# A change to a kernel

A Trainium2 kernel in Tile. Each change is traced through the code before it is run; then its result is given, and at the end why.

## The inputs

From the reference program:

~~~python
D_MODEL = 1024
BATCH = 1
SEQ = 256
DEPTH = 4
N_MIXERS = 3
PLE_DIM = 256
D_FF = 4 * D_MODEL
EPS = 1e-6
NEG_INF = -1e30
S5_GROUP = 16
S5_GROUPS = D_MODEL // S5_GROUP
S5_STATE = 64
S5_CHUNK = 128
FOX_HEADS = 16
FOX_HEAD_DIM = D_MODEL // FOX_HEADS
FOX_IN = 3 * D_MODEL + FOX_HEADS
Q_BLOCK = 128
GLA_HEADS = 4
GLA_KD = D_MODEL // 2
GLA_VD = D_MODEL
GLA_DK = GLA_KD // GLA_HEADS
GLA_DV = GLA_VD // GLA_HEADS
GLA_RANK = 16
GLA_GATE_NORM = 16.0
GLA_CHUNK = 64
GLA_IN = 2 * GLA_KD + 2 * GLA_VD + GLA_RANK
N_A = (DEPTH + 2) // 3
N_B = (DEPTH + 1) // 3
N_C = DEPTH // 3
kernel_name = "hybrid_s5_fox_gla_trunk"
_drawn_inputs = setup_inputs
def setup_inputs(seed: int = 0) -> dict:
    key = jax.random.key(seed)
    ks = iter(jax.random.split(key, 40))
    f32 = jnp.float32
    def nrm(shape, scale):
        return jax.random.normal(next(ks), shape, f32) * scale
    def gain(shape):
        return 1.0 + nrm(shape, 0.02)
    D = D_MODEL
    inputs = {}
    inputs['x'] = nrm((BATCH, SEQ, D), 1.0)
    inputs['p'] = nrm((DEPTH, BATCH, SEQ, PLE_DIM), 1.0)
    inputs['norm_mix'] = gain((DEPTH, D))
    inputs['norm_mlp'] = gain((DEPTH, D))
    inputs['norm_ple'] = gain((DEPTH, D))
    inputs['s5_w_in'] = nrm((N_A, D, D), D ** -0.5)
    inputs['s5_lam_re'] = -0.5 + nrm((N_A, S5_GROUPS, S5_STATE), 0.01)
    inputs['s5_lam_im'] = (math.pi * jnp.arange(S5_STATE, dtype=f32))[None, None, :] + nrm((N_A, S5_GROUPS, S5_STATE), 0.01)
    inputs['s5_log_dt'] = jax.random.uniform(next(ks), (N_A, S5_GROUPS), f32, minval=math.log(1e-3), maxval=math.log(1e-1))
    inputs['s5_b_re'] = nrm((N_A, S5_GROUPS, S5_STATE, S5_GROUP), (2 * S5_GROUP) ** -0.5)
    inputs['s5_b_im'] = nrm((N_A, S5_GROUPS, S5_STATE, S5_GROUP), (2 * S5_GROUP) ** -0.5)
    inputs['s5_c_re'] = nrm((N_A, S5_GROUPS, S5_GROUP, S5_STATE), (S5_STATE) ** -0.5)
    inputs['s5_c_im'] = nrm((N_A, S5_GROUPS, S5_GROUP, S5_STATE), (S5_STATE) ** -0.5)
    inputs['s5_d'] = nrm((N_A, D), 1.0)
    inputs['s5_w_glu'] = nrm((N_A, D, 2 * D), D ** -0.5)
    inputs['s5_w_out'] = nrm((N_A, D, D), D ** -0.5)
    inputs['fox_w_in'] = nrm((N_B, D, FOX_IN), D ** -0.5)
    inputs['fox_b_f'] = jax.random.uniform(next(ks), (N_B, FOX_HEADS), f32, minval=1.0, maxval=5.0)
    inputs['fox_w_out'] = nrm((N_B, D, D), D ** -0.5)
    inputs['gla_w_in'] = nrm((N_C, D, GLA_IN), D ** -0.5)
    inputs['gla_w_g2'] = nrm((N_C, GLA_RANK, GLA_KD), GLA_RANK ** -0.5)
    inputs['gla_b_g'] = nrm((N_C, GLA_KD), 0.1)
    inputs['gla_norm'] = gain((N_C, GLA_VD))
    inputs['gla_w_out'] = nrm((N_C, GLA_VD, D), GLA_VD ** -0.5)
    inputs['mlp_w1'] = nrm((DEPTH, D, D_FF), D ** -0.5)
    inputs['mlp_w2'] = nrm((DEPTH, D_FF, D), D_FF ** -0.5)
    inputs['ple_proj'] = nrm((DEPTH, PLE_DIM, D), PLE_DIM ** -0.5)
    inputs['ple_gate'] = nrm((DEPTH, D, D), D ** -0.5)
    inputs['final_norm'] = gain((D,))
    return inputs
def setup_inputs(seed=0):
    import zlib
    import numpy as np
    out = dict(_drawn_inputs(seed))
    spreads = {}
    factors = {'norm_mix': 3.358,
     'norm_ple': 8.0,
     's5_lam_re': 8.0,
     'gla_b_g': 4.121,
     'gla_norm': 8.0,
     'final_norm': 2.745}
    for name, (base, spread) in spreads.items():
        noise = np.random.default_rng([zlib.crc32(name.encode()), seed]).standard_normal(out[name].shape)
        drawn = base * np.exp(spread * noise) if base else spread * noise
        out[name] = __import__('jax').numpy.asarray(drawn.astype(out[name].dtype))
    for name, factor in factors.items():
        out[name] = (out[name] * factor).astype(out[name].dtype)
    return out
~~~

## The kernel

This version passes the check below. Parts that the changes do not touch are left out, as marked.

~~~python
import math
from contextlib import contextmanager, nullcontext
import concourse.bass as bass
import concourse.tile as tile
from concourse import mybir
from concourse.masks import make_identity
from concourse._compat import with_exitstack
F32 = mybir.dt.float32
F32R = mybir.dt.float32r
BF16 = mybir.dt.bfloat16
AF = mybir.ActivationFunctionType
ALU = mybir.AluOpType
AX = mybir.AxisListType
PSUM = bass.MemoryType.PSUM
T, D, FF, DEPTH = 256, 1024, 4096, 4
# ... lines 16 to 22 stand in the diff
s2 p0 p1 t1 g1 f3 x3 q3 p2 e2 y2 p3 d3 s3 a0 t2 g2 l2 d4 b0 l3 d5 a1 e3 l4 d6 b1 l5 d7 y3 a2 l6 t3 b2 l7 g3 a3 b3"""
MLP = "f0 f1 f2 s00 f3 s10 s20 s30 s01 s11 f4 s21 f5 s31 f6 s40 f7 s50 s60 s70 s41 s51 s61 s71"
def _turn():
    import numpy as np
    left, parts = 2.0 * math.pi, []
    for bits in (12, 12, 24):
        m, e = math.frexp(left)
        c = math.ldexp(round(m * 2 ** bits), e - bits)
        parts.append(float(np.float32(c)))
        left -= parts[-1]
    return parts
# ... lines 34 to 40 left out
class Trunk:
    def __init__(self, ctx, tc, A):
# ... lines 43 to 48 left out
        self.dram = pool("dram", bufs=1, space=bass.MemoryType.DRAM)
# ... lines 50 to 54 left out
        P = 128
        const = lambda name, shape, dt=F32: self.const.tile(shape, dt, name=name)
        self.lam = self.s5_load(0)
        self.gains = const("gains", [P, 3 * DEPTH + 1, 8])
        nc.sync.dma_start(self.gains, A["gains"])
        self.HH = [const(f"h{k}", [P, 2, T]) for k in range(4)]
        self.H = [self.HH[k // 2][:, k % 2] for k in range(8)]
        for k in range(4):
            if k == 2:
                self.raw0 = self.half(A["s5_w_in"][0], 0)
            nc.sync.dma_start(self.HH[k], A["xT"][k * 256:(k + 1) * 256, :].rearrange("(k p) t -> p k t", p=P))
        self.ident = const("ident", [P, P])
        make_identity(nc, self.ident)
        self.mhalf = const("mhalf", [P, 1])
        nc.gpsimd.memset(self.mhalf, -0.5)
        self.mean = const("mean", [P, 1])
        nc.gpsimd.memset(self.mean, 1.0 / D)
        self.ones = const("ones", [P, P])
        nc.gpsimd.memset(self.ones, 1.0)
        self.blk = const("blk", [P, 2])
        nc.gpsimd.affine_select(self.blk[:, 0:1], self.ones[:, :1], [[0, 1]], ALU.is_ge, 0.0, base=63, channel_multiplier=-1)
        nc.gpsimd.affine_select(self.blk[:, 1:2], self.ones[:, :1], [[0, 1]], ALU.is_ge, 0.0, base=-64, channel_multiplier=1)
        self.nblk = const("nblk", [P, 2])
        nc.scalar.mul(self.nblk, self.blk, -1.0)
        self.eye16 = const("eye16", [P, 16])
        eyes = const("eyes", [P, 64])
        nc.vector.tensor_tensor(eyes, self.ident[:, 0:64], self.ident[:, 64:128], ALU.add)
        nc.vector.tensor_tensor(eyes[:, 0:32], eyes[:, 0:32], eyes[:, 32:64], ALU.add)
        nc.vector.tensor_tensor(self.eye16, eyes[:, 0:16], eyes[:, 16:32], ALU.add)
        self.zero = const("zero", [1, 512], BF16)
        nc.gpsimd.memset(self.zero, 0.0)
        self.halfpi = const("halfpi", [P, 1])
        nc.gpsimd.memset(self.halfpi, math.pi / 2)
        self.tms = [const(f"tm{i}", [P, 8, 4, 16]) for i in range(3)]
# ... lines 89 to 91 left out
    def in_order(self, *engines):
        traced = self.nc.cur_bb.bb.instructions
        before = traced[-1]
        yield
        start = next(k for k in reversed(range(len(traced))) if traced[k] is before) + 1
        for e in engines:
            last = None
            for i in [i for i in traced[start:] if i.engine == e]:
                if last is not None:
                    self.tc.add_manual_dep(i, last.name, mybir.DependencyInfo(mybir.DependencyClass.NoSync, mybir.DependencyReason.DATA), reason="in_order")
                last = i
    def masks(self):
        nc, P = self.nc, 128
        const = lambda name, shape, dt=F32: self.const.tile(shape, dt, name=name)
        self.far = const("far", [P, T])
        self.tc.keep_in_program_order(nc.gpsimd.memset(self.far, 0.0))
        nc.gpsimd.affine_select(self.far, self.far, [[-1, T]], ALU.is_ge, 1e30, base=128, channel_multiplier=1)
        self.causal = const("causal", [P, 4, 64], mybir.dt.int8)
# ... lines 110 to 113 left out
    def t2(self, name, shape=(128, 512), dt=F32, tag="s2"):
        return self.sc.tile(list(shape), dt, name=name, tag=tag, bufs=BUFS[tag])
    def a2(self, name, shape=(128, 512), dt=F32):
        return self.t2(name, shape, dt, "a2")
    def g2(self, name, shape=(128, 512), dt=F32):
        return self.t2(name, shape, dt, "g2")
    def f2(self, name, shape=(128, 2, T), dt=F32):
        return self.t2(name, shape, dt, "s2")
    def t4(self, name, shape=(128, 1024), dt=F32, tag="m4"):
        return self.sc.tile(list(shape), dt, name=name, tag=tag, bufs=BUFS[tag])
    def small(self, name, shape, dt=F32, bufs=2):
        return self.sm.tile(list(shape), dt, name=name, bufs=bufs)
    def psum(self, shape=(128, 512), tag="wk"):
        return self.pp.tile(list(shape), F32, name=tag, tag=tag, bufs=BUFS[tag])
    def ktiles(self, name, n=8, tag="x4"):
        return [self.t4(name, (128, 2, 2, T), F32R, tag) for _ in range(n // 2)]
    def raw(self, src, nk, nc_):
        raw = self.wp.tile([128, nk, nc_], F32, name="raw", tag="raw", bufs=BUFS["raw"])
        with self.tc.issue_after(self.raw_after.ins) if self.raw_after else nullcontext():
            self.last_unit = self.nc.sync.dma_start(raw, src.rearrange("(k p) n -> p k n", p=128))
        return raw
    def parts(self, raw, scale=None):
        nc = self.nc
        hi, lo = (self.wp.tile(list(raw.shape), F32R, name=n, tag=t, bufs=BUFS[t]) for n, t in (("whi", "wh"), ("wlo", "wl")))
        if scale is None:
            nc.scalar.copy(hi, raw)
            with self.tc.issue_after(self.lo_after[0].ins) if self.lo_after else nullcontext():
                self.last_lo = nc.vector.tensor_tensor(lo, raw, hi.bitcast(F32), ALU.subtract)
        else:
            nc.scalar.mul(hi, raw, scale)
            nc.vector.scalar_tensor_tensor(lo, raw, scale, hi.bitcast(F32), ALU.mult, ALU.subtract)
        return hi, lo
    def unit(self, src, nk, nc_, scale=None):
        return self.parts(self.raw(src, nk, nc_), scale)
    def units(self, w, nk, cb, scale=None):
        for k in range(0, nk, UK):
            yield k, self.unit(w[k * 128:(k + UK) * 128, cb * 512:(cb + 1) * 512], UK, 512, scale)
    def col(self, ps, x, hi, lo, first, last):
        mm = self.nc.tensor.matmul
        mm(ps, hi, x[:, 0], start=first, stop=False, skip_group_check=True)
        mm(ps, hi, x[:, 1], start=False, stop=False, skip_group_check=True)
        self.last_mm = mm(ps, lo, x[:, 0], start=False, stop=last, skip_group_check=True)
    def dense(self, x, w, evac, cbs=(0, 1), scale=None, mid=None, tags=("acc", "acc")):
        nk = 2 * len(x)
        i = 0
        for cb in cbs:
            ps = [self.psum((128, 2, T), tags[cb % 2]) for _ in range(2)]
            for k0, (hi, lo) in self.units(w, nk, cb, scale):
# ... lines 162 to 167 left out
    def pairs(self, ps, x, hi, lo, k, first, last):
        for n in range(4):
            s = slice(n * 128, (n + 1) * 128)
# ... lines 171 to 173 left out
    def wide(self, ps, x, hi, lo, k, first, last):
        mm = self.nc.tensor.matmul
        for n in range(4):
            s = slice(n * 128, (n + 1) * 128)
            v = [x[(k + i) // 2][:, (k + i) % 2] for i in range(UK)]
            for i in range(UK):
                mm(ps[n], hi[:, i, s], v[i], start=first and i == 0, stop=False, skip_group_check=True)
            for i in range(UK):
                self.last_mm = mm(ps[n][:, 0], lo[:, i, s], v[i][:, 0], start=False, stop=last and i == UK - 1, skip_group_check=True)
    def banks(self, tags):
        return [self.psum((128, 2, T), t) for t in tags]
    def summed(self, dst, ps):
        for i, p in enumerate(ps):
            self.nc.scalar.copy(dst[:, i], p[:, 1])
            self.nc.vector.tensor_tensor(dst[:, i], p[:, 0], dst[:, i], ALU.add)
        return dst
    def rows(self, x, w, cb, evac):
        mm = self.nc.tensor.matmul
        nk = 2 * len(x)
        ps = [self.psum(tag="acc") for _ in range(2)]
        for k0, (hi, lo) in self.units(w, nk, cb):
            for half in range(2):
                t = slice(half * 128, (half + 1) * 128)
# ... lines 197 to 213 left out
        ps = self.psum((128, 4, 128), tag)
# ... lines 215 to 236 left out
    def squares(self):
        nc = self.nc
        acc = None
        for k in range(4):
# ... lines 241 to 244 left out
            else:
                acc = sq
# ... lines 247 to 250 left out
        ps = self.psum((128, 2))
# ... lines 252 to 255 left out
    def inverse_root(self, ps, power=-0.5):
# ... lines 257 to 266 left out
        ps = self.psum((128, T))
# ... lines 268 to 379 left out
        ps = self.psum((16, T))
# ... lines 381 to 384 left out
    def fox(self, l):
        nc, A = self.nc, self.A
        NH, HD = 16, 64
# ... lines 388 to 399 left out
        cf = self.a2("cf", (NH, 2, T))
# ... lines 401 to 441 left out
        for cb in range(2):
# ... lines 443 to 445 left out
            for quad in range(2):
                hs = list(range(quad * 4, quad * 4 + 4))
                parts = [(0, hs), (1, hs[:2]), (1, hs[2:])]
# ... lines 449 to 451 left out
                po = self.psum((128, 2, T), "po")
# ... lines 453 to 457 left out
    def gla(self, l):
        nc, A = self.nc, self.A
        NH, DK, DV = 4, 128, 256
# ... lines 461 to 486 left out
        nc.scalar.activation(kd, last, AF.Exp, scale=1.0 / 16.0)
# ... lines 488 to 516 left out
        state = [self.a2("state", (128, 2, DV)) for b in range(2)]
        os = [[None, None], [None, None]]
        att = []
        for half in range(2):
# ... lines 521 to 529 left out
            att.append(at)
        for half in range(2):
            at = att[half]
            for b in range(2):
                po = self.psum((128, 2, DV))
                for c in range(2):
                    cs = slice(c * 64, (c + 1) * 64)
                    ts = slice(half * 128 + c * 64, half * 128 + (c + 1) * 64)
                    first = half == 0 and c == 0
                    final = half == 1 and c == 1
                    for hh in range(2):
                        h = 2 * b + hh
                        nc.tensor.matmul(po[cs, hh, :], at[cs, h, :], v[half][b][cs, hh * DV:(hh + 1) * DV], start=True, stop=first)
                        if not first:
                            nc.tensor.matmul(po[cs, hh, :], e1[:, h, ts], state[b][:, hh, :], start=False, stop=True)
                    if final:
                        continue
                    pu = self.psum((128, 2, DV))
# ... lines 548 to 551 left out
                    if first:
                        nc.vector.tensor_copy(state[b], pu)
                    else:
                        for hh in range(2):
                            nc.vector.scalar_tensor_tensor(state[b][:, hh, :], state[b][:, hh, :], kd[:, 2 * b + hh, 2 * half + c],
                                                           pu[:, hh, :], ALU.mult, ALU.add)
                ss = self.small("oss", [128, 2])
                for hh in range(2):
                    junk = self.sc.tile([128, DV], BF16, name="junk", tag="junk", bufs=1)
                    nc.scalar.activation(junk, po[:, hh, :], AF.Square, accum_out=ss[:, hh:hh + 1])
                nc.gpsimd.tensor_scalar(ss, ss, 1.0 / DV, EPS, ALU.mult, ALU.add)
                nc.gpsimd.tensor_tensor(ss, ss, self.mhalf.broadcast_to([128, 2]), ALU.pow)
                o = self.t2("o", (128, 2, DV))
                for hh in range(2):
                    nc.vector.scalar_tensor_tensor(o[:, hh, :], po[:, hh, :], ss[:, hh:hh + 1], gn[:, b, hh * DV:(hh + 1) * DV], ALU.mult, ALU.mult)
                os[half][b] = o.rearrange("p h d -> p (h d)")
        oT = self.ktiles("o")
        for b in range(2):
            def gate(half, ps):
                nc.scalar.activation(sr[:, half], ps, AF.Silu, scale=rows[:, half:half + 1])
            sr = self.t4("silu", (128, 2, 512), tag="c4")
# ... lines 573 to 577 left out
    def two(self, dst, a, b, c, d, op, tmp):
        V = self.nc.vector
        V.tensor_tensor(dst, a, b, ALU.mult)
        V.tensor_tensor(tmp, c, d, ALU.mult)
        V.tensor_tensor(dst, dst, tmp, op)
# ... lines 583 to 586 left out
    def s5_scalars(self, j, late=False):
        nc = self.nc
        V = nc.vector
        lam = self.lam if self.lam is not None else self.s5_load(j)
# ... lines 591 to 593 left out
        (nc.sync if late else nc.gpsimd).dma_start(sd, self.A["s5_dT"][j])
        new = lambda name: self.small(name, [128, 32], bufs=1)
        tt = V.tensor_tensor
# ... lines 597 to 605 left out
        V.tensor_scalar(k, th, 1.0 / (2.0 * math.pi), magic, ALU.mult, ALU.add)
        V.tensor_scalar(k, k, magic, None, ALU.subtract)
        for c in TURN:
            V.tensor_scalar(t, k, c, None, ALU.mult)
            tt(th, th, t, ALU.subtract)
        sh, ch, sn, cs = new("sh"), new("ch"), new("sn"), new("cs")
        yield
        nc.scalar.activation(sh, th, AF.Sin, scale=0.5)
        V.tensor_scalar(t, th, -1.0, None, ALU.mult)
        yield
        tt(t, t, th, ALU.min)
        nc.scalar.activation(ch, t, AF.Sin, scale=0.5, bias=self.halfpi)
        yield
        tt(sn, sh, ch, ALU.mult)
        V.tensor_scalar(sn, sn, 2.0, None, ALU.mult)
        tt(cs, sh, sh, ALU.mult)
        V.tensor_scalar(cs, cs, -2.0, 1.0, ALU.mult, ALU.add)
# ... lines 623 to 626 left out
        def cmul(dst, x, y, *shape):
            dims = "abc"[:len(shape)]
            tmp = [prod[:, i, :math.prod(shape)].rearrange(f"x ({' '.join(dims)}) -> x {' '.join(dims)}", **dict(zip(dims[1:], shape[1:]))) for i in range(2)]
            self.two(dst[0], x[0], y[0], x[1], y[1], ALU.subtract, tmp[0])
            self.two(dst[1], x[0], y[1], x[1], y[0], ALU.add, tmp[1])
# ... lines 632 to 637 left out
        yield
        if not late:
            self.tab = self.s5_table(j, F)
# ... lines 641 to 643 left out
        tt(den, den, t, ALU.add)
        nc.vector.reciprocal(den, den)
        V.tensor_scalar(nr, are, -1.0, None, ALU.add)
        G = self.small("cpow", [128, 4, 2, 5, 8], bufs=1)
        blocks = lambda x: x.rearrange("x (b p) -> x b p", b=4)
        g = lambda m: (G[:, :, 0, m, :], G[:, :, 1, m, :])
        gs = lambda a, b: tuple(G[:, :, i, a:b, :].rearrange("x b m p -> x m b p") for i in range(2))
        self.two(cre, nr, lr, aim, li, ALU.add, t)
        tt(g(0)[0], blocks(cre), blocks(den), ALU.mult)
        self.two(cim, aim, lr, nr, li, ALU.subtract, t)
        tt(g(0)[1], blocks(cim), blocks(den), ALU.mult)
        yield
        a1, a2 = (tuple(blocks(x) for x in power(m)) for m in (1, 2))
        cmul(g(1), g(0), a1, 4, 8)
        yield
        cmul(gs(2, 4), gs(0, 2), tuple(x.unsqueeze(1).broadcast_to([128, 2, 4, 8]) for x in a2), 2, 4, 8)
        cmul(g(4), g(2), a2, 4, 8)
        yield
        F1, by_pair = self.small("F1", [128, 2, 32, 8], bufs=1), self.small("F8", [128, 32, 2, 8], bufs=1)
        F8 = by_pair.rearrange("x p i k -> x i p k")
        ri = lambda f: (f[:, 0], f[:, 1]) if f is F1 else (f[:, 1], f[:, 0])
        c2, s2 = new("c2"), new("s2x")
        V.tensor_scalar(t, sn, -2.0, None, ALU.mult)
        tt(c2, t, sn, ALU.mult)
        V.tensor_scalar(c2, c2, 1.0, None, ALU.add)
        tt(s2, t, cs, ALU.mult)
        V.tensor_scalar(s2, s2, -1.0, None, ALU.mult)
        V.tensor_scalar(t, s2, -2.0, None, ALU.mult)
        tt(t, t, s2, ALU.mult)
        V.tensor_scalar(F1[:, 0, :, 0], t, 1.0, None, ALU.add)
        V.tensor_scalar(t, s2, 2.0, None, ALU.mult)
        tt(F1[:, 1, :, 0], t, c2, ALU.mult)
        at = lambda f, a, b: tuple(x[:, :, a:b] for x in ri(f))
        rep = lambda f, a, n: tuple(x[:, :, a:a + 1].broadcast_to([128, 32, n]) for x in ri(f))
        for m in (1, 2, 4):
            yield
# ... lines 680 to 682 left out
        for x, y in zip(ri(F8), ri(F1)):
            V.tensor_copy(x[:, :, 1], y[:, :, 7])
        yield
        cmul(at(F8, 2, 3), at(F8, 1, 2), at(F8, 1, 2), 32, 1)
        cmul(at(F8, 3, 5), at(F8, 1, 3), rep(F8, 2, 2), 32, 2)
        yield
        cmul(at(F8, 5, 8), at(F8, 1, 4), rep(F8, 4, 3), 32, 3)
        d = self.small("dd", [128, 8, 16], bufs=1)
        self.tc.keep_in_program_order(V.tensor_tensor(d, self.eye16.unsqueeze(1).broadcast_to([128, 8, 16]), sd.unsqueeze(2).broadcast_to([128, 8, 16]), ALU.mult))
        r4 = new("r4")
        tt(r4, mag, mag, ALU.mult)
        tt(r4, r4, r4, ALU.mult)
        q = dict(cpow=G, powers=F, r4=r4, F1=F1, F8=by_pair, d=d)
        return q
    def s5_table(self, j, F):
        nc = self.nc
        ps = self.psum((128, 2, 128), "mk")
        nc.tensor.matmul(ps.rearrange("p i x -> p (i x)"), self.zero[:, 0:128], self.zero[:, 0:256], start=True, stop=True)
        for i in range(2):
            nc.tensor.transpose(ps[:, i, :], F[:, i].rearrange("x s p -> x (s p)"), self.ident)
# ... lines 703 to 712 stand in the diff
        for i in range(2):
# ... lines 714 to 721 stand in the diff
        nc, v = self.nc, self.ident.rearrange("x (s p) -> x p s", p=32)[:, b * 8:(b + 1) * 8]
        nc.scalar.copy(self.pick.rearrange("x p (c s) -> x p c s", s=4), v.unsqueeze(2).broadcast_to([128, 8, 16, 4]))
# ... lines 724 to 735 stand in the diff
        return bc
    def s5_in(self, b, bT, cf, ahead=False):
# ... lines 738 to 756 stand in the diff
        ps = slice(b * 8, b * 8 + 8)
        rot = self.t4("rot", (128, 8, 2, 64), tag="c4" if ahead else "m4")
        other = self.scratch((8, 2, 64))
        F1 = [q["F1"][:, i, ps, :].unsqueeze(2).broadcast_to([128, 8, 16, 8]) for i in range(2)]
        F8 = q["F8"][:, ps].rearrange("x p i a -> x p (i a)").unsqueeze(3).broadcast_to([128, 8, 16, 8])
        for t, f in zip((rot, other), F1):
            nc.vector.tensor_tensor(t.rearrange("x p i (a b) -> x p (i a) b", b=8), f, F8, ALU.mult)
        yield
        nc.vector.tensor_tensor(rot[:, :, 0], rot[:, :, 0], other[:, :, 1], ALU.add)
        nc.vector.tensor_tensor(rot[:, :, 1], rot[:, :, 1], other[:, :, 0], ALU.subtract)
        return self.keep(b, 1, rot, ahead)
    def scratch(self, shape):
        return self.sc.tile([128, *shape], F32, name="scratch", tag="win", bufs=BUFS["win"])
    def s5_way_out(self, q, b, bc, ahead=False):
        nc = self.nc
        ps = slice(b * 8, b * 8 + 8)
        Q = self.sc.tile([128, 2, 5, 8, 16], F32, name="qo", tag="qo", bufs=BUFS["qo"])
        other = self.scratch((2, 5, 8, 16))
        pw = q["cpow"][:, b].rearrange("x i m p -> x (i m) p").unsqueeze(3).broadcast_to([128, 10, 8, 16])
        for i, t in enumerate((Q, other)):
            nc.vector.tensor_tensor(t.rearrange("x i m p c -> x (i m) p c"), bc[:, 2 + i].unsqueeze(1).broadcast_to([128, 10, 8, 16]), pw, ALU.mult)
        yield
        f, g = (t.rearrange("x i m p c -> x i (m p c)") for t in (Q, other))
        nc.vector.tensor_tensor(f[:, 0], f[:, 0], g[:, 1], ALU.subtract)
        nc.vector.tensor_tensor(f[:, 1], f[:, 1], g[:, 0], ALU.add)
        qo = [Q[:, i] for i in range(2)]
        out = [self.keep(b, 2, qo[i][:, 1:5], ahead, i * 512) for i in range(2)]
        yield
        bx = self.t2("bx", (128, 2, 8, 2, 16), tag="bx")
        for g in range(2):
            nc.scalar.activation(bx[:, 0, :, g, :], bc[:, 0], AF.Identity, scale=self.blk[:, g:g + 1])
            nc.scalar.activation(bx[:, 1, :, g, :], bc[:, 1], AF.Identity, scale=self.nblk[:, g:g + 1])
        dd = q["d"][:, 2 * b:2 * b + 2]
        return out, qo, bx, dd
    def s5_inside(self, b, out, qo, bx, dd, ahead=False):
        nc = self.nc
        pk = self.psum((128, 2, 4, 16), "mk")
        rows = [slice(32 * r, 32 * r + 32) for r in range(4)]
        for h in range(2):
            for i in range(2):
                for r in range(4):
                    p = 2 * r + h
                    nc.tensor.matmul(pk[rows[r], h], bx[:, i, p].rearrange("x g c -> x (g c)"), qo[i][:, 0:4, p, :],
                                     start=h == i == 0, stop=False, skip_group_check=True)
        for r in range(4):
            nc.tensor.matmul(pk[rows[r], :, 0, :], self.ident[rows[r], rows[r]], dd[rows[r]], start=False, stop=True, skip_group_check=True)
        kk = self.t2("kk", (128, 2, 64))
        nc.scalar.copy(kk, pk.rearrange("x h l c -> x h (l c)"))
        if not ahead and b == 0:
            self.lags = self.dram.tile([4, 32, 512], F32, name="lags")
# ... lines 807 to 811 left out
    def s5_lags(self, b, kk, queues):
        tm = self.tms[b % len(self.tms)]
        v = tm.rearrange("(x s) p i c -> x s p (i c)", s=4)
# ... lines 815 to 818 left out
        return tm
    def flat(self, t):
        dims = " ".join("abcde"[:len(t.shape) - 1])
        return t.rearrange(f"x {dims} -> x ({dims})")
    def flat2(self, t):
        return t.rearrange("x i p n -> x i (p n)")
    def keep(self, b, i, t, ahead, at=0):
        if ahead:
            f = self.flat(t)
            self.nc.gpsimd.dma_start(self.kept[0][b, i, 0:f.shape[0], at:at + f.shape[1]], f)
        return t
    def s5_inputs(self, u):
        U = self.t2("U", (128, 8, 64))
# ... lines 832 to 857 stand in the diff
        return R, P, W
    def s5_turned(self, R, P, W, rot, split):
        V = self.nc.vector
        s, c = rot[:, :, 0], rot[:, :, 1]
        V.memset(P[:, :, :, 0:1], 0.0)
        r, c, s = R[:, :, :, 0:63], c[:, :, 0:63], s[:, :, 0:63]
        V.tensor_tensor(P[:, :, :, 1:64], r, c.unsqueeze(1).broadcast_to([128, 2, 8, 63]), ALU.mult)
        if split:
            V.memset(W[:, :, :, 0:1], 0.0)
            V.tensor_tensor(W[:, 0, :, 1:64], r[:, 1], s, ALU.mult)
            V.scalar_tensor_tensor(W[:, 1, :, 1:64], r[:, 0], -1.0, s, ALU.mult, ALU.mult)
            return [[P[:, i], W[:, i]] for i in range(2)]
        w = W[:, :, :, 1:64]
        V.tensor_tensor(w, r, s.unsqueeze(1).broadcast_to([128, 2, 8, 63]), ALU.mult)
# ... lines 872 to 892 stand in the diff
        for i in range(4):
            self.nc.tensor.transpose(pg[:, :, i::4], G[:, i].rearrange("x p c -> x (p c)"), self.ident)
        self.nc.scalar.copy(hi, pg)
        return pg
    def s5_ahead(self, l):
        j = l // 3
        q = yield from self.s5_scalars(j, late=True)
        self.kept = self.dram.tile([4, 4, 128, 1024], F32, name="kept"), q["r4"]
        yield
        yield
        tab = self.s5_table(j, q["powers"])
        made = self.s5_fetch_in(j, 0), self.s5_fetch_powers(tab, 0), self.s5_fetch_out(j, 0)
        yield
        parts = None
        for b in range(4):
            bT, cf, bc = made
            yield
            yield from self.s5_rot(q, b, ahead=True)
            yield
            if parts:
                self.s5_inside(b - 1, *parts, ahead=True)
            yield from self.s5_in(b, bT, cf, ahead=True)
            yield
            parts = yield from self.s5_way_out(q, b, bc, ahead=True)
            if b < 3:
                made = self.s5_fetch_in(j, b + 1), self.s5_fetch_powers(tab, b + 1), self.s5_fetch_out(j, b + 1)
        yield
        yield
        self.s5_inside(3, *parts, ahead=True)
    def s5(self, l):
# ... lines 923 to 929 left out
        for b, sg in enumerate(self.sg):
# ... lines 931 to 934 left out
            self.dense(gT, A["s5_w_glu"][l // 3], left, (b,), tags=("acc", "wk"))
        self.lo_after, self.raw_after = [], None
        self.out_proj(m, A["s5_w_out"][l // 3])
    def s5_start(self, l):
        nc, A = self.nc, self.A
        j = l // 3
        first = self.kept is None
        w_in, w_glu = A["s5_w_in"][j], A["s5_w_glu"][j]
        v = {}
        us, parts, rots, ins, outs, xs, states, Gs, units, bcs, bTs = ({} for _ in range(11))
        gT = []
        q = {}
        def fetch(b, i, shape, tag):
            t = self.t4("kept", shape, tag=tag)
            f = self.flat(t)
            self.tc.keep_in_program_order(nc.gpsimd.dma_start(f, self.kept[0][b, i, :, :f.shape[1]]))
            return t
        def decay(b):
            d0 = self.t2("decay", (128, 8, 64))
            nc.scalar.copy(d0, (q["r4"] if first else self.kept[1])[:, b * 8:(b + 1) * 8].unsqueeze(2).broadcast_to([128, 8, 64]))
# ... lines 955 to 958 left out
        def w(i, between=None):
            with self.tc.issue_after(v["mm"].ins) if "mm" in v else nullcontext():
                product(i, between)
        def product(i, between):
            b, i = i // 2, i % 2
            if i == 0:
                us[b] = self.psum((128, 2, T), "acc")
            ps = us[b]
            raw = units.pop(("h", 2 * b + i))
            for n in range(2):
                c = slice(n * 128, (n + 1) * 128)
                for k in range(4):
                    self.last_mm = nc.tensor.matmul(ps[:, n], raw[:, k, c], x[4 * i + k], start=i == k == n == 0, stop=i == 1 and k == 3, skip_group_check=True)
                if n == 0 and between:
                    between()
        def u(b):
            t = self.t2("u", (128, 2, 4, 64))
            last = nc.vector.tensor_tensor(t.rearrange("x k s j -> x k j s"), us[b].rearrange("x k (j s) -> x k j s", s=4),
                                           v["r"].rearrange("x (j s) -> x j s", s=4).unsqueeze(1).broadcast_to([128, 2, 64, 4]), ALU.mult)
            us[b] = self.s5_inputs(t.rearrange("x k s j -> x k (s j)"))
            return last
        def c(_):
            for k in range(8):
                nc.scalar.activation(x[k], self.H[k], AF.Identity, scale=self.gains[:, l, k:k + 1])
            v["sq"] = self.squares()
        def n(_):
            v["ms"] = self.mean_squares(v["sq"])
        def z(i):
            if i == 0:
                v["rows"] = self.inverse_root(v["ms"])
            else:
                v["r"] = self.rstd(v["rows"])
        def f(b):
# ... lines 992 to 998 stand in the diff
                rots[b] = fetch(b, 1, (128, 8, 2, 64), "m4"), decay(b)
        def j_(b):
            bcs[b] = self.s5_fetch_out(j, b, self.tc.keep_in_program_order)
        def q_(b):
            t = fetch(b, 2, (128, 2, 4, 8, 16), "m4")
            outs[b] = [t[:, i] for i in range(2)], self.s5_lags(b, self.kept[0][b, 3, 0:32, 0:512].rearrange("x (p f) -> x p f", p=8), (nc.gpsimd,))
        def r(b):
            rots[b] = drain(self.s5_rot(q, b) if b else rot), decay(b)
        def i(b):
            ins[b] = drain(self.s5_in(b, *parts[b]))
        def o(b):
            outs[b] = drain(self.s5_way_out(q, b, bcs[b]))
# ... lines 1011 to 1017 stand in the diff
            states[b] = self.s5_turned(*states[b], rots[b][0], first)
        def y(b):
            Gs[b] = self.s5_outputs(us[b], states[b], *outs[b])
        def t(b):
            gT.extend([] if gT else self.ktiles("g"))
            Gs[b] = self.s5_turn_over(Gs[b], gT[b][:, :, 0])
        def g(b):
            hi, lo = gT[b][:, :, 0], gT[b][:, :, 1]
            v["last"] = nc.vector.tensor_tensor(lo, Gs[b], hi.bitcast(F32), ALU.subtract)
        def P(cb):
# ... lines 1028 to 1032 left out
            v["praws"].append(self.raw(A["ple_proj"][l][:, cb * 512:(cb + 1) * 512], UK, 512))
        def p(_):
# ... lines 1035 to 1037 left out
        def ahead(i):
            with nullcontext() if first else self.tc.issue_after(self.last_gelu.ins):
                units[i % 2, i // 2] = self.parts(units[i % 2, i // 2])
        def gate(cb, b):
            if b == 0:
                v[cb] = self.banks(("acc", "wk") if cb else ("acc", "acc"))
            self.pairs(v[cb], gT, *units.pop((cb, b)), 2 * b, b == 0, b == 3)
            if b == 3:
                sg = [self.f2("sg") for _ in range(2)]
                for d, ps in zip(sg, v[cb]):
                    nc.scalar.activation(d, ps, AF.Sigmoid)
                self.sg.append(sg)
        steps = dict(D=D, w=w, u=u, c=c, n=n, z=z, f=f, j=j_, q=q_, r=r, i=i, o=o, k=k, x=x_, s=s, e=e, y=y, t=t, g=g, P=P, p=p, d=d, l=ahead, a=lambda b: gate(0, b),
# ... lines 1051 to 1056 left out
        x = [self.t4("x", (128, 4, T), tag="x4") for _ in range(2)]
        x = [x[k // 4][:, k % 4] for k in range(8)]
        if first:
# ... lines 1060 to 1062 left out
            scalars, v["ms"] = self.s5_scalars(j), self.psum((128, 2))
            def scaled(k):
                for i in range(2 * k, 2 * k + 2):
                    nc.scalar.activation(x[i], self.H[i], AF.Identity, scale=self.gains[:, l, i:i + 1])
# ... lines 1067 to 1069 left out
            def mean(k, sq):
                for i in range(2):
                    for half in range(2):
                        nc.tensor.matmul(v["ms"][:, half:half + 1], sq[:, i, half * 128:(half + 1) * 128], self.mean, start=k == i == half == 0,
                                         stop=k == 3 and i == 1, skip_group_check=True)
            with self.in_order(mybir.EngineType.Activation, mybir.EngineType.PE):
                warm = self.psum((128, 128), "po")
                def busy(n):
                    for _ in range(n):
# ... lines 1079 to 1089 left out
                def between():
# ... lines 1091 to 1093 left out
                    sq.append(scaled(3))
# ... lines 1095 to 1102 left out
                with self.in_order(mybir.EngineType.DVE):
                    z(1)
                    rot = self.s5_rot(q, 0)
                    next(rot)
                    f(0)
                    v["mm"] = self.last_mm
                    v["u"] = u(0)
            run("f1 j1")
        def rest():
            with self.tc.issue_after(v["u"].ins) if first else nullcontext():
                return run(FIRST if first else LATER)
        return rest
    def final(self, out):
        nc = self.nc
        gain = self.t4("gain", (128, 8, 128))
        for k in range(8):
            nc.gpsimd.tensor_scalar(gain[:, k], self.ident, self.gains[:, 3 * DEPTH, k:k + 1], None, ALU.mult)
        ms = self.psum((128, 2))
        hT = [[self.psum((128, 4, 128), tag) for tag in tags] for tags in (("acc", "acc"), ("po", "mk"))]
        sq = [self.t4("sq", (128, 4, T), tag="c4") for _ in range(2)]
        halves = [slice(half * 128, (half + 1) * 128) for half in range(2)]
        def turn(k):
            for half, t in enumerate(halves):
                nc.tensor.matmul(hT[k // 4][half][:, k % 4], self.H[k][:, t], gain[:, k], start=True, stop=True)
        def mean(x, first, last):
            for half, t in enumerate(halves):
                self.last_mm = nc.tensor.matmul(ms[:, half:half + 1], x[:, t], self.mean, start=first and half == 0, stop=last, skip_group_check=True)
        for k in range(4):
            nc.scalar.activation(sq[0][:, k], self.H[k], AF.Square)
        nc.vector.tensor_tensor(sq[0][:, 0:2], sq[0][:, 0:2], sq[0][:, 2:4], ALU.add)
        with self.tc.issue_after(self.last_mm.ins):
# ... lines 1134 to 1139 left out
        for k in range(4, 8, 2):
            with self.tc.issue_after(self.last_mm.ins):
                for i in range(2):
                    mean(sq[1][:, k + i - 4], False, k + i == 7)
            with self.tc.issue_after(self.last_mm.ins):
# ... lines 1145 to 1147 left out
        for half in range(2):
            o = self.t4("fin", (128, 2, 512))
            for c in range(2):
# ... lines 1151 to 1153 left out
                else:
                    nc.scalar.activation(v, ps, AF.Identity, scale=r[:, half:half + 1])
            nc.sync.dma_start(out[half * 128:(half + 1) * 128, :], o.rearrange("t c f -> t (c f)"))
@with_exitstack
def trunk_kernel(ctx, tc, A, out, plan=None):
    t = Trunk(ctx, tc, A)
    if plan is None:
        plan = [(k, l) for l in range(DEPTH) for k in (("s5", "fox", "gla")[l % 3], "mlp", "ple")]
    for i, (kind, l) in enumerate(plan):
        if kind == "s5" and t.ahead is not None:
            for _ in t.ahead:
# ... lines 1165 to 1171 left out
def layout(inputs):
    import numpy as np
    a = {k: np.asarray(v) for k, v in inputs.items()}
    o = {k: a[k] for k in ("mlp_w1", "mlp_w2", "ple_proj", "ple_gate", "s5_w_in", "s5_w_out")}
    o["xT"] = a["x"][0].T
    gains = np.concatenate([a["norm_mix"], a["norm_mlp"], a["norm_ple"], a["final_norm"][None]])
    o["gains"] = gains.reshape(3 * DEPTH + 1, 8, 128).transpose(2, 0, 1)
    o["pT"] = a["p"][:, 0].transpose(0, 2, 1)
    for k in ("fox_w_in", "fox_w_out", "gla_w_in", "gla_w_g2", "gla_norm", "gla_w_out"):
        o[k] = a[k][0]
    o["fox_bf"] = a["fox_b_f"][0][:, None]
    o["gla_bg"] = a["gla_b_g"][0].reshape(4, 128).T
    side = lambda w: w.reshape(8, 128, 16).transpose(1, 0, 2)
    o["fox_wf"] = side(o["fox_w_in"][:, 3072:])
# ... lines 1186 to 1197 stand in the diff
    return {k: np.ascontiguousarray(v) for k, v in o.items()}
def kernel(**inputs):
    import concourse.bacc as bacc
    from concourse.bass_utils import run_bass_kernel_spmd
    nc = bacc.Bacc("TRN2", target_bir_lowering=False, num_devices=1)
    arrays = layout(inputs)
    A = {k: nc.dram_tensor(k, v.shape, mybir.dt.from_np(v.dtype), kind="ExternalInput").ap() for k, v in arrays.items()}
    out = nc.dram_tensor("out", (T, D), F32, kind="ExternalOutput").ap()
    with tile.TileContext(nc, schedule_with_timeline_sim=True) as tc:
        trunk_kernel(tc, A, out)
    r = run_bass_kernel_spmd(nc, [arrays], core_ids=[0])
    return r.results[0]["out"].reshape(1, T, D)
~~~

## The check

Each version is built for the chip and then run in the instruction-level simulator with its race detector on. The run must end, and the outputs must be finite and agree with the reference within bounds. A version can fail by a data race, a semaphore race, a deadlock, NaN or inf, wrong values, a read of memory that it has not written, or a refusal by the build. The simulator fills memory that was never written with NaN and refuses most reads of bytes that still belong to an earlier tile. Tile gives a tile its slot at its first write; tiles of one tag take their slots in the order in which the code first writes them, while other ready work may be reordered; a deadlock over slots is found when the kernel is built.

## Change 1, to the kernel above

~~~diff
--- before.py
+++ after.py
@@ -16,7 +16,7 @@
 EPS = 1e-6
 UK = 2
 BUFS = {"raw": 3, "wh": 4, "wl": 4, "x4": 4, "m4": 6, "win": 1, "c4": 6, "qo": 2, "tm": 3, "s2": 10, "a2": 4, "wt": 4, "g2": 2, "bx": 1,
-        "acc": 3, "wk": 3, "po": 1, "mk": 1}
+        "v1": 2, "acc": 3, "wk": 3, "po": 1, "mk": 1}
 FIRST = """i0 w2 w3 r0 x0 f2 w4 o0 j2 P0 s0 k0 w5 u1 w6 d0 e0 y0 r1 i1 f3 x1 t0 o1 j3 k1 g0 u2 w7 l0 P1 d1 s1 a0 p0 e1 y1 r2 i2 x2 t1 o2 k2 g1 u3 p1 p2 d2 p3 d3 l1 b0 l2 d4 a1
 d5 s2 e2 y2 l3 b1 r3 i3 x3 t2 o3 k3 g2 l4 d6 a2 l5 d7 b2 s3 e3 y3 l6 l7 t3 g3 a3 b3"""
 LATER = """D0 D2 D1 D3 c0 w0 w2 n0 z0 f0 q0 w1 z1 D4 D5 u0 w3 P0 u1 w4 D6 D7 d0 x0 s0 w5 d1 f1 q1 x1 e0 w6 y0 u2 s1 w7 t0 l0 g0 f2 x2 u3 P1 e1 q2 y1 l1 d2
@@ -703,10 +703,10 @@
         ct = self.a2("ct", (128, 2, 2, 64))
         nc.scalar.copy(ct.rearrange("x i g n -> x i (g n)"), ps)
         self.ct = ct
-        tab = self.dram.tile([2, 4, 4, 2, 8, 64], F32, name=f"tab{j}")
+        tab = self.dram.tile([2, 4, 4, 2, 2, 4, 64], F32, name=f"tab{j}")
         for i in range(2):
             for g in range(2):
-                nc.gpsimd.dma_start(tab[g, :, :, i].rearrange("s b p n -> (s b) p n"), ct[:, i, g, :])
+                nc.gpsimd.dma_start(tab[g, :, :, :, i].rearrange("s b h p n -> (s b h) p n"), ct[:, i, g, :])
         return tab
     def s5_spread(self, b):
         out = []
@@ -714,8 +714,8 @@
             ps = self.psum()
             for p in range(8):
                 for g in range(2):
-                    self.last_mm = self.nc.tensor.matmul(ps[g * 64:(g + 1) * 64, p * 64:(p + 1) * 64], self.pick[:, p], self.ct[:, i, g, :], start=True, stop=True, skip_group_check=True)
-            out.append(ps)
+                    self.last_mm = self.nc.tensor.matmul(ps[g * 64:(g + 1) * 64, p * 64:(p + 1) * 64], self.pick[:, p], self.ct[:, i, g ^ (p > 3), :], start=True, stop=True, skip_group_check=True)
+            out.append(ps.rearrange("x (h k) -> x h k", h=2))
         return out
     def s5_pick(self, b):
         self.pick = self.t2("pick", (128, 8, 64))
@@ -724,12 +724,14 @@
     def s5_fetch_in(self, j, b, pin=lambda x: x):
         bT = self.t4("bT", (128, 2, 512), tag="wt")
         pin(self.nc.gpsimd.dma_start(bT, self.A["s5_bT"][j, b]))
-        return bT
+        return bT.rearrange("x i (h k) -> x i h k", h=2)
     def s5_fetch_powers(self, tab, b, pin=lambda x: x):
-        cf = self.t4("coef", (128, 2, 512), tag="wt")
+        cf = self.t4("coef", (128, 2, 2, 256), tag="wt")
         for g in range(2):
-            pin(self.nc.gpsimd.dma_start(cf[g * 64:(g + 1) * 64], tab[g, :, b].rearrange("s i p n -> s (i p n)").unsqueeze(0).broadcast_to([16, 4, 1024])))
-        return cf
+            for h in range(2):
+                pin(self.nc.gpsimd.dma_start(cf[g * 64:(g + 1) * 64, h].rearrange("x i k -> x (i k)"),
+                                             tab[g ^ h, :, b, h].rearrange("s i p n -> s (i p n)").unsqueeze(0).broadcast_to([16, 4, 512])))
+        return [cf[:, :, i] for i in range(2)]
     def s5_fetch_out(self, j, b, pin=lambda x: x):
         bc = self.g2("bc", (128, 4, 8, 16))
         pin(self.nc.gpsimd.dma_start(bc, self.A["s5_bc"][j, :, b]))
@@ -738,19 +740,19 @@
         nc = self.nc
         if not ahead:
             w = [self.wp.tile([128, 2, 8, 64], F32, name=n, tag=n, bufs=BUFS[n]) for n in ("wh", "wl")]
-            f = [t.rearrange("x i p n -> x i (p n)") for t in w]
+            f = [t.rearrange("x i (h p) n -> x i h (p n)", h=2) for t in w]
             re, im = cf
-            nc.vector.tensor_tensor(f[0], bT, re.unsqueeze(1).broadcast_to([128, 2, 512]), ALU.mult)
+            nc.vector.tensor_tensor(f[0], bT, re.unsqueeze(1).broadcast_to([128, 2, 2, 256]), ALU.mult)
             nc.vector.tensor_tensor(f[1][:, 0], bT[:, 0], im, ALU.mult)
             nc.vector.scalar_tensor_tensor(f[1][:, 1], bT[:, 1], -1.0, im, ALU.mult, ALU.mult)
             return [[w[0][:, 0], w[1][:, 1]], [w[1][:, 0], w[0][:, 1]]]
         win = self.t4("win", (128, 2, 8, 64), tag="c4")
-        w = [self.flat(win[:, i]) for i in range(2)]
-        t = self.scratch((2, 512))
+        w = [win[:, i].rearrange("x (h p) n -> x h (p n)", h=2) for i in range(2)]
+        t = self.scratch((2, 2, 256))
         t = [t[:, i] for i in range(2)]
-        self.two(w[0], bT[:, 0], cf[:, 0], bT[:, 1], cf[:, 1], ALU.subtract, t[0])
-        yield
-        self.two(w[1], bT[:, 0], cf[:, 1], bT[:, 1], cf[:, 0], ALU.add, t[1])
+        self.two(w[0], bT[:, 0], cf[0], bT[:, 1], cf[1], ALU.subtract, t[0])
+        yield
+        self.two(w[1], bT[:, 0], cf[1], bT[:, 1], cf[0], ALU.add, t[1])
         self.keep(b, 0, win, ahead)
     def s5_rot(self, q, b, ahead=False):
         nc = self.nc
@@ -832,26 +834,30 @@
         for p in range(8):
             queue = self.nc.scalar if p % 2 else self.nc.sync
             queue.dma_start(U[:, p], u[p % 4 * 32:p % 4 * 32 + 32, p // 4].rearrange("x (s j) -> x s j", s=4))
-        return U
+        V = self.t2("V", (128, 4, 64), tag="v1")
+        for g in range(2):
+            self.nc.scalar.copy(V[g * 64:(g + 1) * 64], U[(1 - g) * 64:(2 - g) * 64, 4:8])
+        return U, V
     def s5_way_in(self, U, win):
-        xs = []
+        xs = [self.psum((128, 2, 4, 64)) for _ in range(2)]
+        gs = [slice(g * 64, (g + 1) * 64) for g in range(2)]
         for ri in range(2):
-            px = self.psum((128, 8, 64))
-            for p in range(8):
+            for p in range(4):
                 for i, w in enumerate(win[ri]):
-                    for g in range(2):
-                        r = slice(g * 64, (g + 1) * 64)
-                        self.nc.tensor.matmul(px[r, p, :], w[r, p], U[r, p, :], start=i == 0, stop=i == len(win[ri]) - 1, skip_group_check=True)
-            xs.append(px)
+                    for h in range(2):
+                        for g in range(2):
+                            self.nc.tensor.matmul(xs[h][gs[g ^ h], ri, p], w[gs[g], 4 * h + p], U[gs[g], 4 * h + p], start=i == 0,
+                                                  stop=i == len(win[ri]) - 1, skip_group_check=True)
         return xs
     def s5_states(self, xs, rot, d0):
         V = self.nc.vector
         R, P, W = (self.t4(n, (128, 2, 8, 64), tag="c4") for n in ("R", "P", "W"))
-        X, Y = (t.rearrange("x i p j -> x (i p j)").rearrange("x (p i j) -> x p i j", p=8, i=2) for t in (P, W))
-        for t, px in zip((X, Y), xs):
-            V.tensor_tensor(t, px.unsqueeze(2).broadcast_to([128, 8, 2, 64]), rot, ALU.mult)
-        V.tensor_tensor(R[:, 0], X[:, :, 1], Y[:, :, 0], ALU.add)
-        V.tensor_tensor(R[:, 1], X[:, :, 0], Y[:, :, 1], ALU.subtract)
+        for h, (t, px) in enumerate(zip((P, W), xs)):
+            p = slice(4 * h, 4 * h + 4)
+            t = self.flat(t).rearrange("x (r p i j) -> x r p i j", r=2, p=4, i=2)
+            V.tensor_tensor(t, px.unsqueeze(3).broadcast_to([128, 2, 4, 2, 64]), rot[:, p].unsqueeze(1).broadcast_to([128, 2, 4, 2, 64]), ALU.mult)
+            V.tensor_tensor(R[:, 0, p], t[:, 0, :, 1], t[:, 1, :, 0], ALU.add)
+            V.tensor_tensor(R[:, 1, p], t[:, 0, :, 0], t[:, 1, :, 1], ALU.subtract)
         flat = lambda t: t.rearrange("x p j -> x (p j)")
         for i in range(2):
             V.tensor_tensor_scan(flat(R[:, i]), flat(d0), flat(R[:, i]), 0.0, ALU.mult, ALU.add)
@@ -872,21 +878,21 @@
         V.tensor_tensor(P[:, 0, :, 1:64], P[:, 0, :, 1:64], w[:, 1], ALU.add)
         V.tensor_tensor(P[:, 1, :, 1:64], P[:, 1, :, 1:64], w[:, 0], ALU.subtract)
         return [[P[:, 0]], [P[:, 1]]]
-    def s5_outputs(self, U, terms, out, tm):
-        nc = self.nc
-        py = self.psum((128, 8, 64), "mk")
+    def s5_outputs(self, us, terms, out, tm):
+        nc = self.nc
+        py = [self.psum((128, 4, 64), tag) for tag in ("mk", "po")]
         gs = [slice(g * 64, (g + 1) * 64) for g in range(2)]
-        def add(x, w, start=False, stop=False):
-            for p in range(8):
-                for g in range(2):
-                    nc.tensor.matmul(py[gs[g], p, :], x[gs[g], p, :], w[gs[g], :, p] if w is not tm else w[gs[g], p], start=start and p == 0,
-                                     stop=stop and p == 7, skip_group_check=True)
-        add(U, tm, start=True)
         parts = [(t[n], out[i]) for n in range(len(terms[0])) for i, t in enumerate(terms)]
-        for n, (t, w) in enumerate(parts):
-            add(t, w, stop=n == len(parts) - 1)
+        for n in range(-1, len(parts)):
+            for p in range(4):
+                for h in range(2):
+                    for g in range(2):
+                        q, r = 4 * h + p, gs[g ^ h]
+                        x, w = (us[h][r, p], tm[r, q]) if n < 0 else (parts[n][0][r, q], parts[n][1][r, :, q])
+                        nc.tensor.matmul(py[h][gs[g], p, :], x, w, start=n < 0 and p == 0, stop=n + 1 == len(parts) and p == 3, skip_group_check=True)
         G = self.t2("G", (128, 4, 8, 16))
-        self.last_gelu = nc.scalar.activation(G, py.rearrange("x p (i c) -> x i p c", i=4), AF.Gelu_apprx_tanh)
+        for h in range(2):
+            self.last_gelu = nc.scalar.activation(G[:, :, 4 * h:4 * h + 4], py[h].rearrange("x p (i c) -> x i p c", i=4), AF.Gelu_apprx_tanh)
         return G
     def s5_turn_over(self, G, hi):
         pg = self.psum((128, 2, T), "po")
@@ -992,7 +998,7 @@
             if first:
                 bT = bTs[b] if b in bTs else self.s5_fetch_in(j, b, self.tc.keep_in_program_order)
                 cf = self.s5_fetch_powers(self.tab, b, self.tc.keep_in_program_order) if b else None
-                parts[b] = bT, [cf[:, i] for i in range(2)] if b else self.s5_spread(b)
+                parts[b] = bT, cf if b else self.s5_spread(b)
             else:
                 win = fetch(b, 0, (128, 2, 8, 64), "win")
                 ins[b] = [[win[:, i]] for i in range(2)]
@@ -1011,7 +1017,7 @@
         def k(b):
             outs[b] = self.s5_inside(b, *outs[b])
         def x_(b):
-            xs[b] = self.s5_way_in(us[b], ins[b])
+            xs[b] = self.s5_way_in(us[b][0], ins[b])
         def s(b):
             states[b] = self.s5_states(xs[b], *rots[b])
         def e(b):
@@ -1186,12 +1192,17 @@
     o["gla_wg"] = side(o["gla_w_in"][:, 3072:])
     n = a["s5_lam_re"].shape[0]
     o["s5_w_glu"] = a["s5_w_glu"].reshape(n, 4, 8, 2, 16, 2 * D).transpose(0, 1, 3, 2, 4, 5).reshape(n, D, 2 * D)
-    state = lambda v: v.reshape(n, 32, 2, 64).transpose(0, 2, 3, 1).reshape(n, 128, 32)
+    def turned(v, g, p):
+        v = np.moveaxis(v, (g, p), (0, 1))
+        v = np.stack([np.where((np.arange(v.shape[1]) % 8 > 3).reshape(-1, *[1] * (v.ndim - 2)), v[1 - i], v[i]) for i in range(2)])
+        return np.moveaxis(v, (0, 1), (g, p))
+    state = lambda v: turned(v.reshape(n, 32, 2, 64), 2, 1).transpose(0, 2, 3, 1).reshape(n, 128, 32)
     ldt = np.broadcast_to(a["s5_log_dt"][:, :, None], a["s5_lam_re"].shape)
     o["s5_lam"] = np.stack([state(a["s5_lam_re"]), state(a["s5_lam_im"]), state(ldt)], axis=2)
-    b = lambda v: v.reshape(n, 4, 8, 2, 64, 16).transpose(0, 3, 4, 1, 2, 5).reshape(n, 128, 4, 8, 16)
-    c = lambda v: v.reshape(n, 4, 8, 2, 16, 64).transpose(0, 3, 5, 1, 2, 4).reshape(n, 128, 4, 8, 16)
-    o["s5_dT"] = a["s5_d"].reshape(n, 4, 4, 2, 32).transpose(0, 2, 4, 1, 3).reshape(n, 128, 8)
+    b = lambda v: turned(v.reshape(n, 4, 8, 2, 64, 16), 3, 2).transpose(0, 3, 4, 1, 2, 5).reshape(n, 128, 4, 8, 16)
+    c = lambda v: turned(v.reshape(n, 4, 8, 2, 16, 64), 3, 2).transpose(0, 3, 5, 1, 2, 4).reshape(n, 128, 4, 8, 16)
+    d = a["s5_d"].reshape(n, 4, 4, 2, 2, 16)
+    o["s5_dT"] = np.concatenate([d[:, :, :2], d[:, :, 2:, :, ::-1]], axis=2).transpose(0, 2, 4, 5, 1, 3).reshape(n, 128, 8)
     bT = lambda v: np.broadcast_to(v.reshape(n, 4, 8, 2, 64, 16).transpose(0, 1, 3, 5, 2, 4)[:, :, :, :, None], (n, 4, 2, 16, 4, 8, 64)).reshape(n, 4, 128, 512)
     o["s5_bT"] = np.stack([bT(a["s5_b_re"]), bT(a["s5_b_im"])], axis=3)
     o["s5_bc"] = np.stack([b(a["s5_b_re"]), b(a["s5_b_im"]), c(a["s5_c_re"]), c(a["s5_c_im"])], axis=3)
~~~

### Trace

1. The hunks in order.
- `BUFS`: new SBUF tag `"v1": 2`.
- `s5_table`: `tab` becomes (g, s, b, h, i, p4, n); four DMAs from `ct`.
- `s5_spread`: moving operand `ct[:, i, g ^ (p > 3)]`; result viewed (h k).
- `s5_fetch_in`, `s5_fetch_powers`: `bT` viewed (i h k); `cf` is (h, i, 256), four DMAs, returned as a list.
- `s5_in`: views (h, 256) on `wh`, `wl`, `c4`, `win` tiles.
- `s5_inputs`: new `V` (128, 4, 64), tag `v1`, two ScalarE copies across partition halves.
- `s5_way_in`: two `wk` banks indexed by h; output rows `gs[g ^ h]`.
- `s5_states`: one pass per h over `P`, `W`, `R` (`c4`).
- `s5_outputs`: banks `mk` and `po`; two Gelu instructions.
- `f`, `x_`: pass `cf` and `us[b][0]`.
- `layout`: `turned` swaps g for pairs p % 8 > 3 in lam, B, C; `s5_dT` reversed for those pairs; `s5_bT` unswapped.

2. The table. Columns of `F` are (s p) with 32 pairs, so `ct` partition = s·32 + b·8 + h·4 + p4. The destination `(s b h p) n` with i fixed has 128 rows in that order. `ct[:, i, g]` comes from swapped lam: slot g holds true group g ^ h. Pair 5 of block 1 (h=1): slot 0 holds group 1. The four DMAs (i, g) cover all of `tab`. With i now between h and p, `(s b h)` merges with stride 512 and `p n` is a run of 256; three dims describe it.

3. Do the coefficients match `bT`? `bT` rows are true g. `s5_fetch_powers` writes `cf[g rows, h]` from `tab[g ^ h]`, whose true group is (g ^ h) ^ h = g. g=0,h=1: slot 1, true group 0, rows 0..63. All four (g, h) quarters of `cf` are written, 512 floats each; the tile stays 1024 floats in `wt`. `s5_spread` for p=4..7 reads slot `g ^ True` = g ^ 1, again true group g. Its operands span 128 partitions, a single row tile. `cf[:, :, i]` is (128, 2, 256), matching `bT[:, i]` (h, k); `f[0]` has three free dims. The ahead path uses `cf[0]`, `cf[1]` on the list with the same shape. This pairing holds.

4. `s5_way_in`, by hand with ri=0, p=0, i=0: (h0,g0) reads rows 0..63, writes `xs[0]` rows 0..63; (h0,g1) reads 64..127, writes `xs[0]` 64..127; (h1,g0) reads 0..63, writes `xs[1]` 64..127; (h1,g1) reads 64..127, writes `xs[1]` 0..63. State of group g, h=1 lands on rows g ^ 1, the swapped layout that `rot` and `decay` (from swapped lam) expect.
Does `start=i == 0` clear an open group? First layer, `len(win[ri])` = 2: for one (ri, p), i=0 starts in each bank on all four quadrants, i=1 adds; the next p starts only after both. No group is open across a start.
Do two row tiles collide? The Trainium skill, PSUM — Partial Sum Buffer, states that two row tiles of one tiling mode writing one bank × quadrant collide and that two different engines on different quadrants of a bank run clean. In `xs[0]` row tile 0 always writes quadrants 0-1 and row tile 64 quadrants 2-3; in `xs[1]` the reverse, fixed over every ri and p. Each bank × quadrant has one row tile. Two `wk` slots are taken, both now written at the first trip; the earlier code also needed both before `s5_states` released either.

5. `s5_states`. For h=0, `t` views `P` as (r, p4, i, j) = 2·4·2·64 = 1024 floats, fully written; operands have four free dims and one PSUM input, `px`. Old: `R0 = X[:,:,1] + Y[:,:,0]`, X = re·rot, Y = im·rot. New: `t[:, 0, :, 1] + t[:, 1, :, 0]` is re·rot1 + im·rot0; `R1` is re·rot0 − im·rot1. Equal. h=0 and h=1 fill p 0..3 and 4..7 of `R` before the scan. `t` keeps (p i j) contiguous, and `px`'s steps (256, 64, 0, 1) merge to (64, 0, 1), since 256 = 4 · 64.

6. `V`. g=0: `V[0:64]` from `U[64:128, 4:8]`; g=1: `V[64:128]` from `U[0:64, 4:8]`. `U` is written by the eight DMAs just above; `V` is fully written. Input and output start at partitions 64 and 0, 64 partitions each, SBUF to SBUF. The Trainium skill does not say whether ScalarE accepts differing start partitions here, and no printed passing line shows one; this stays a build risk (H) that cannot be closed.
ScalarE neighbours: the odd-p `dma_start`s of `U` precede the copies; the copies wait on the `U` DMAs of p = 4..7, which depend only on `u`.

7. Slots of `v1`, two. `V(b)` is written at `u b`, released after `y b`. FIRST: u0 (before the list), u1, y0, u2, y1, u3, y2, y3; u2 follows y0, u3 follows y1, at most two live.
LATER: u0, u1, x0, s0, x1, e0, y0, u2, s1, ..., x2, u3, P1, e1, q2, y1. At u3, `V1` and `V2` are unreleased: three in code order. Is that a deadlock? `V3`'s copy waits for the matmuls of `y1` that read `V1` to finish. `y1` needs `e1` (DVE, on `R`, `P`, `W` of s1, written earlier), `q1` (earlier), `V1`, `mk`, `po`, and a `G` slot in `s2`. None reads `V3`. Same-tag order: `G1` in `s2` follows `U3`, which is written by DMA without `V3`. `s2` live near y1: u3, U1, U2, U3, decay 2, G1, under 10; `u` tiles free once `U` is loaded. `rest` sets no `in_order` on ScalarE for LATER in the printed lines, so Gelu of `y1` may pass the waiting copy, and the matmuls of `y1` do not need ScalarE. `V3`'s reader `y3` is much later. A cycle would need an edge from lines that are left out.

8. `s5_outputs`. For h=1: `us[1][r, p]` with r = `gs[g ^ 1]` is `U` rows of group g, pair 4+p, on the swapped half; output `py[1][gs[g]]` is true g. States and `out` (swapped C) sit on r likewise. `tm[r, q]` is built from `kk`, whose rows are (r, g slot, c) from swapped `bx`; `s5_dT` reverses g for r ≥ 2, i.e. p = 2r + h' ≥ 4, and transposes to (r, g, c | b, h'). The mapping of `kk` to `tm` is in lines 807-818, left out.
Accumulation: only n=-1, p=0 starts, once per bank × half; p=1..3 overwrite on cleared bits; later n add. `py[0]` rows g come from row tile g, `py[1]` rows g from tile g ^ 1, so one row tile per quadrant again. Both Gelu halves together fill `G`.

9. The `po` slot, one buffer. Users per block: `py[1]`, which is new, at y b, then `pg` at t b, held until g b. FIRST: y0 t0 g0 y1 t1 g1 y2 t2 g2 y3; LATER: y0 t0 g0 y1 t1 g1 y2 t2 g2 y3 in that order as well (y1 after g0, y2 after g1, y3 after g2). `py[1]` frees at its Gelu, before `t` can read `G`. `warm` in `po` precedes all of them.

10. Space. `v1` adds 2 × 1024 = 2048 bytes per partition; the pool total cannot be formed from the printed lines. PSUM stays 3+3+1+1 = 8 banks.

11. Weighing. Index mapping, accumulation flags and bank quadrants close in steps 2-5 and 8. Possible faults, none certain: a build refusal on the partition-shifting copy or on 2 KiB of space, then a slot stall on `v1` at u3 in LATER, which step 7 resolves through `y1`. The riskiest new access is the `V` copy and its read in `s5_outputs`, closed for data by `for g in range(2)` writing both halves and `r = gs[g ^ h]`. The forecast is a pass.

Verdict before the run: it passes the check (chance of passing: 66 in 100).

### Result

The version passed the check. It also gave the right result on a Trainium2 chip.

## Why change 1 passed

A near version failed with a data race:

~~~text
PsumBankConflict: PSUM bank conflict (core 0): PE WRITE(po_646) and the earlier PE WRITE(po_646) both use PSUM bank 3, partitions 0-31, and nothing orders them: the earlier instruction is PE instruction #235 and engine PE is only synchronized with PE instructions through #199. PSUM collision: two Tensor Engine matmuls from different row tiles (stationary operands at SBUF partitions 0 and 64, tiling mode 64x64) write the same PSUM bank quadrant (partitions 0-63 and 0-63) without ordering. The PE array runs different row tiles of one tiling mode concurrently; on trn2 this is NRT error 1004 (PSUM_COLLISION) at 4 or more fp32 columns per matmul and silently wrong sums at 1-2 columns.
[cut]
~~~

From that version to this one (the hunks that bear on the fault; 4 others are left out):

~~~diff
--- before.py
+++ after.py
@@ -836,5 +835,8 @@
             queue = self.nc.scalar if p % 2 else self.nc.sync
             queue.dma_start(U[:, p], u[p % 4 * 32:p % 4 * 32 + 32, p // 4].rearrange("x (s j) -> x s j", s=4))
-        return U
+        V = self.t2("V", (128, 4, 64), tag="v1")
+        for g in range(2):
+            self.nc.scalar.copy(V[g * 64:(g + 1) * 64], U[(1 - g) * 64:(2 - g) * 64, 4:8])
+        return U, V
     def s5_way_in(self, U, win):
         xs = [self.psum((128, 2, 4, 64)) for _ in range(2)]
@@ -877,21 +879,16 @@
         V.tensor_tensor(P[:, 1, :, 1:64], P[:, 1, :, 1:64], w[:, 0], ALU.subtract)
         return [[P[:, 0]], [P[:, 1]]]
-    def s5_outputs(self, U, terms, out, tm):
+    def s5_outputs(self, us, terms, out, tm):
         nc = self.nc
         py = [self.psum((128, 4, 64), tag) for tag in ("mk", "po")]
         gs = [slice(g * 64, (g + 1) * 64) for g in range(2)]
         parts = [(t[n], out[i]) for n in range(len(terms[0])) for i, t in enumerate(terms)]
-        def add(n, p):
-            for h in range(2) if n else (p // 4,):
-                for g in range(2):
-                    q = 4 * h + p % 4
-                    x, w = (U, tm[gs[g], q]) if n == 0 else (parts[n - 1][0], parts[n - 1][1][gs[g ^ h], :, q])
-                    r = gs[g] if n == 0 else gs[g ^ h]
-                    nc.tensor.matmul(py[h][gs[g], p % 4, :], x[r, q, :], w, start=n == p % 4 == 0, stop=n == len(parts) and p == 3, skip_group_check=True)
-        for p in range(8):
-            add(0, p)
-        for n in range(1, len(parts) + 1):
+        for n in range(-1, len(parts)):
             for p in range(4):
-                add(n, p)
+                for h in range(2):
+                    for g in range(2):
+                        q, r = 4 * h + p, gs[g ^ h]
+                        x, w = (us[h][r, p], tm[r, q]) if n < 0 else (parts[n][0][r, q], parts[n][1][r, :, q])
+                        nc.tensor.matmul(py[h][gs[g], p, :], x, w, start=n < 0 and p == 0, stop=n + 1 == len(parts) and p == 3, skip_group_check=True)
         G = self.t2("G", (128, 4, 8, 16))
         for h in range(2):
~~~

The tightest place is the h=1 bank of `s5_outputs`, `py[1]` in tag `po`. The rule comes from the Trainium skill, PSUM — Partial Sum Buffer: unordered TensorE writes from different row tiles of one tiling mode into one bank × quadrant collide. The message agrees with it.

The near version chose `r = gs[g] if n == 0 else gs[g ^ h]`. For h=1, g=0, the `U` term wrote `py[1]` partitions 0-63 with its stationary operand at SBUF partition 0, and the state terms wrote the same partitions from partition 64. This matches the message: `po_646`, "partitions 0 and 64", output "0-63 and 0-63". The message does not quote lines, but in the printed code `py[1]` is the only `po` tile written by 64-row matmuls, so the pair is a `U` matmul and a later state-term matmul.

This version uses `q, r = 4 * h + p, gs[g ^ h]` for every n. That needs the inputs of pairs 4-7 on the opposite half, which `V` supplies from `U[(1 - g) * 64:(2 - g) * 64, 4:8]`; the per-slot `bx` and the reversed `s5_dT` put the rows of `kk` in the same order, which the left-out lines of `s5_lags` carry to `tm`. Each bank × quadrant then has one row tile. In the original kernel every `add` read and wrote `gs[g]`, which protected it. The chip run gave the right result.

The trace in hindsight. The forecast was right. Step 8 decided it: "`py[1]` rows g from tile g ^ 1, so one row tile per quadrant again" closes the conflict that the near version hit; step 4 made the same check for `xs`. One remark in step 4 is false, without effect on the verdict: the earlier code did not need both `wk` banks before `s5_states` released either, because its first multiplication read `xs[0]` alone and could free that bank before `xs[1]` was written; only the new code, which interleaves the two banks, needs both at once, and `wk` has three slots. The result settles step 6's doubt about the ScalarE copy across partition halves, which built and ran correctly on the chip, step 7's `v1` stall at u3 in LATER, and step 10's 2048 bytes. Step 7 rested on left-out lines for ordering edges, step 8 on the unprinted `kk` to `tm` mapping, step 9 on the unprinted use of `warm`.

To carry over. When a change moves 64-row matmul operands between partition halves, list for each PSUM bank × quadrant the start partition of every stationary operand that writes it, across all terms of the accumulation; without an ordering, those of one tiling mode must all be the same.
